# A change to a kernel

A Trainium2 kernel in raw Bass. Each change is traced through the code before it is run; then its result is given, and at the end why.

## The inputs

From the reference program:

~~~python
D_MODEL = 1024
BATCH = 1
SEQ = 512
DEPTH = 1
D_RNN = D_MODEL
RNN_BLOCKS = 16
RNN_BLOCK_W = D_RNN // RNN_BLOCKS
CONV_W = 4
LRU_C = 8.0
HEAD_DIM = 64
N_Q_HEADS = D_MODEL // HEAD_DIM
N_KV_HEADS = 4
GQA_GROUP = N_Q_HEADS // N_KV_HEADS
WINDOW = 128
ATTN_BLOCK = WINDOW
ROPE_THETA = 10000.0
Q_W = N_Q_HEADS * HEAD_DIM
KV_W = N_KV_HEADS * HEAD_DIM
D_FF = 4 * D_MODEL
PLE_DIM = 256
NORM_EPS = 1e-6
IN_WIDTHS = [D_RNN, D_RNN, Q_W, KV_W, KV_W, D_MODEL, D_MODEL]
IN_TOTAL = int(sum(IN_WIDTHS))
SPLIT_IDX = [int(v) for v in np.cumsum(IN_WIDTHS)[:-1]]
DEPTH_2 = 2
ROPE_THETA_2 = 500000.0
MAX_POS_OFFSET = 4096
A_HEAD_DIM = 64
A_HEADS = D_MODEL // (2 * A_HEAD_DIM)
A_ROT = A_HEAD_DIM // 4
A_PATTERNS = ((128, 1), (512, 4), (2048, 16))
B_HEADS = D_MODEL // 128
B_Q_LORA = 3 * D_MODEL // 8
B_KV_LORA = D_MODEL // 4
B_NOPE = 64
B_ROPE = 32
B_V = 64
C_HEAD_DIM = 64
C_HEADS = D_MODEL // (2 * C_HEAD_DIM)
C_ROT = C_HEAD_DIM // 4
CONV_WIDTH = 3
Q_BLOCK = 128
def setup_inputs(seed=0):
    out = dict(first_inputs(seed))
    for name, value in second_inputs(seed + 1).items():
        if name != "x":
            out[name + "_2"] = value
    return out
def setup_inputs(seed=0):
    import zlib
    import numpy as np
    out = dict(_drawn_inputs(seed))
    spreads = {}
    factors = {'g_mix': 8.0,
     'conv_b': 3.671,
     'b_rg': 8.0,
     'b_ig': 8.0,
     'q_gain': 8.0,
     'k_gain': 8.0,
     'sinks': 25.058,
     'g_mlp': 3.841,
     'g_ple': 64.0,
     'ab_q_norm_2': 44.296,
     'ab_w_q_up_2': 4.503,
     'ab_kv_norm_2': 64.0,
     'c_subln_2': 26.367,
     'ffn_conv_b_2': 8.0}
    for name, (base, spread) in spreads.items():
        noise = np.random.default_rng([zlib.crc32(name.encode()), seed]).standard_normal(out[name].shape)
        drawn = base * np.exp(spread * noise) if base else spread * noise
        out[name] = __import__('jax').numpy.asarray(drawn.astype(out[name].dtype))
    for name, factor in factors.items():
        out[name] = (out[name] * factor).astype(out[name].dtype)
    return out
~~~

## The kernel

This version passes the check below. Parts that the changes do not touch are left out, as marked.

~~~python
import math
from contextlib import ExitStack
from dataclasses import dataclass
import numpy as np
import concourse.bass as bass
from concourse import mybir
ALU = mybir.AluOpType
ACT = mybir.ActivationFunctionType
AX = mybir.AxisListType
F32 = mybir.dt.float32
F32R = mybir.dt.float32r
I32 = mybir.dt.int32
P = 128
S = 512
D = 1024
KT = D // P
HD = 64
# ... lines 18 to 21 left out
PLE_KT = 2
# ... lines 23 to 70 left out
    def up(self, sem, *key, by=1):
        self.count[sem] += by
        if not self.writing:
            assert key not in self.value, key
            self.value[key] = (sem, self.count[sem])
            self.chunk_at[key] = self.chunk
        assert self.value[key] == (sem, self.count[sem]), key
        return self.sems[sem], by
    def at(self, *key):
        while key in self.alias:
# ... lines 81 to 86 left out
        for key in keys:
# ... lines 88 to 92 left out
    def then_inc(self, sem, by):
        return self
# ... lines 95 to 100 left out
    def activation(self, *a, **k):
        return self
# ... lines 103 to 106 left out
    def scalar_tensor_tensor(self, *a, **k):
        return self
# ... lines 109 to 122 left out
    def dma_start(self, *a, **k):
        return self
class Plan:
# ... lines 126 to 130 left out
    def add(self, kind, *key, **fields):
        self.steps.append(Step(kind, key, **fields))
    def take(self, home, *events):
        before = self.free.get(home, ())
        self.free[home] = events
        return before
# ... lines 137 to 144 left out
    def this_bank(self, b, *events):
        assert not self.bank_open[b]
        self.uses += 1
        self.bank_used[b] = self.uses
        return self.take(("bank", b), *events)
    def later(self, products, fn):
        self.due.append([products, fn])
# ... lines 152 to 154 left out
    def products(self, jobs, op, kts, operand, offset=0):
# ... lines 156 to 158 left out
        for i, kt in enumerate(kts):
            for job, (tag, name, nt, (b, before)) in enumerate(jobs):
                last = i == len(kts) - 1
# ... lines 162 to 185 left out
    def split(self, op, i, home, src, after, free, hi="act", lo="pool", rows=slice(0, P)):
        before = self.take(home, *free)
        self.add("split", op, i, buf=home, tmp=src, before=before, before_tmp=after, arg=(hi, lo, rows))
# ... lines 189 to 208 left out
def make_plan():
# ... lines 210 to 214 left out
    qk = [("qk", i) for i in range(4)]
    pt = [("pt", i) for i in range(3)]
    X = [("x", i) for i in range(8)]
    class Moment:
# ... lines 219 to 221 left out
        def square(self, src, after, tmps):
# ... lines 223 to 227 left out
            else:
                tmp = p.next_of(*tmps)
                before = p.take(tmp, ("accum", self.norm, k))
                p.add("square", self.norm, k, buf=tmp, tmp=src, before=before, before_tmp=after)
                p.add("accum", self.norm, k, buf=self.parts[i], tmp=tmp, before=self.ready[i],
                      before_tmp=(("square", self.norm, k),), arg=("dve", "pool")[i])
# ... lines 234 to 237 left out
        def root(self, got, scale, eps, per_head=False, out=None, frees=(), over=1, step=None):
# ... lines 239 to 242 left out
            p.add("root", self.norm, bank=b, buf=out or self.parts[0], tmp=self.parts[0], before=p.take(out, *frees) if out else (),
                  before_tmp=p.take(step, ("rstd", self.norm)) if step else (), arg=(scale, eps, over, step))
    def rms_norm(norm, dst, x_event, pair_free, rstd_free):
        mom = Moment(norm, [t[4], t[5]])
        def tile(k):
            tmp = p.next_of("norm_t", t[0:2])
# ... lines 249 to 257 left out
    def add_to_x(stage, n, b, tag, scale=1.0):
# ... lines 259 to 262 left out
    norm_tile, norm_square, norm_finish = rms_norm("mix", a, lambda k: ("load", f"x{k}"), mix_free, (("gate_a_in", 7),))
# ... lines 264 to 269 left out
    def rotate(key, src, src_after, dst_op, dst_i, dst_home, dst_free, matrix, s0, s1, first_bank=(0, 2)):
        b, before = p.bank(*first_bank, ("rot_sin", *key))
        p.add("rotate", *key, bank=b, buf=(src, s0, s1), before=src_after, before_bank=before,
              before_tmp=p.take(s0, ("rot_add", *key)) + p.take(s1, ("hi", dst_op, dst_i), ("lo", dst_op, dst_i)),
# ... lines 274 to 276 left out
    def head_values(key, src, src_after, parts, free):
        b, before = p.bank(0, 2, ("v_lo", *key, len(parts) - 1))
        p.add("head_values", *key, bank=b, buf=src, before=src_after, before_bank=before, arg=parts,
              before_tmp=sum((p.take(("vv", k), *free(k)) for k, _ in parts), ()))
        p.free[src] = p.free.get(src, ()) + (("v_turned", *key),)
    def qkv_first(g):
# ... lines 283 to 288 left out
        for kind, j in [("k", 0)] + [("q", j) for j in range(4)] + [("v", 0)]:
# ... lines 290 to 304 left out
            def norm(mom=mom, s=s, kind=kind, j=j, head=head):
                got = (2, p.this_bank(2, ("rstd" if kind == "k" else "log", mom.norm)))
                mom.root(got, 1.0 / HD, RMS_EPS, per_head=True, frees=(("head_scaled", *head),), step=m[5] if kind == "k" else None)
                def scale():
                    p.add("head_scale", *head, buf=s, tmp=mom.parts[0], before=(("rstd", mom.norm),))
                def turn():
                    dst = ("k1", g, qk[g % 2]) if kind == "k" else ("q", 4 * g + j, h[4 * g + j])
# ... lines 312 to 331 left out
    def window_values(g, i):
# ... lines 333 to 335 left out
        for step in range(width + 2):
            if step < width:
# ... lines 338 to 340 left out
                dst = p.next_of("pt", pt)
                p.split("pt1", key, dst, ("bank", b), (("turned1", *key),), (("pv1", *key),), lo="dve")
                moved.append(dst)
            if step >= 2:
                cb = step - 2
                before = p.this_bank(7, ("att_lo", g, n)) if par == 0 and cb == 0 else ()
                p.add("pv1", g, i, cb, buf=moved[cb], before_bank=before, first=par == 0 and cb == 0,
                      last=par == 1 and cb == width - 1)
# ... lines 349 to 452 left out
    norm_tile, norm_square, norm_finish = rms_norm("mlp", h, lambda k: ("x", "mix", k), (("tile", "w_up", 31),),
                                                   (("relu", 31),))
    def add_mixed(n, b):
        add_to_x("mix", n, b, "w_out")
        norm_tile(n)
# ... lines 458 to 474 stand in the diff
    for grp in range(n_grp):
        def squared_relu(j, b, grp=grp):
            s, u = p.next_of("ffn", t[0:4]), grp * KT + j
            p.add("relu", u, n=u, bank=b, buf=s, before=p.take(s, ("hi", f"up{grp}", j), ("lo", f"up{grp}", j)))
            p.split(f"up{grp}", j, a[j], s, (("relu2", u),), (("tile", f"w_down{grp}", 7),), lo="dve")
# ... lines 480 to 491 left out
    def project_p(layer, n_from, n_to):
        for n in range(n_from, n_to):
            got = p.bank(0, 6, ("ple_p", layer, n))
            tag = f"w_ple_proj{layer}"
            yield from p.products([(tag, tag, n, got)], f"p{layer}", list(range(PLE_KT)), qk[0:2])
            p.add("ple_p", layer, n, n=n, bank=got[0], buf=m[n], before=p.take(m[n], ("ple_mul", layer, n)))
            yield
    def embed(layer, src_op, src, dst_op, dst, dst_free, scaled):
        def gate(n, b):
            g = p.next_of("ple", t[0:2])
            p.add("ple", layer, n, n=n, bank=b, buf=g, before=p.take(g, ("x", f"ple{layer}", n)),
                  before_tmp=p.take(X[n]) + (p.x_now[n],), arg=scaled)
            p.x_now[n] = ("x", f"ple{layer}", n)
            if dst is not None:
                p.split(dst_op, n, dst[n], X[n], (("x", f"ple{layer}", n),), dst_free, lo="dve" if n % 2 else "pool")
                p.free[X[n]] = (("hi", dst_op, n), ("lo", dst_op, n))
# ... lines 508 to 514 stand in the diff
    embed(0, "ple", h, "ab", a, (("tile", "ab_latent", 5),), True)
    p.add("logs")
    def softmax_map(unit, q, k, rows, probs, turned, mask=False, second=False):
        waiting = None
        for qt in range(4):
            b = p.next_of("scores", [2, 3, 4])
            before = p.this_bank(b, ("masked" if mask else "exp", unit, qt))
# ... lines 522 to 533 left out
    def times_values(unit, units, probs, vv, first, last, room, bank_free):
        moved = []
        for ct in range(8):
            if ct < 4:
# ... lines 538 to 540 left out
                dst = room[ct]
                p.split("pt", key, dst, ("bank", b), (("turned", unit, ct),), (("pv", unit, ct),), lo="dve")
                moved.append(dst)
            else:
                c = ct - 4
                before = p.this_bank(7, *bank_free) if c == 0 and first else ()
                p.add("pv", unit, c, n=c, buf=moved[c], tmp=vv, before_bank=before, first=first and c == 0,
                      last=last and c == 3)
# ... lines 549 to 554 left out
        for kind in ("q", "k", "v"):
# ... lines 556 to 636 left out
    def latent_softmax(hh):
        return softmax_map(8 + hh, ("lat_q", hh, qk[2 * (hh % 2)]), ("lat_k", hh, qk[2 * (hh % 2) + 1]), slice(0, B_DIM),
# ... lines 639 to 646 left out
    for slot in range(n_ab + 3):
# ... lines 648 to 652 left out
        elif slot == n_a:
            p.flush()
            p.free["cos", 0], p.free["sin", 0] = (("rot_cos", "ab_", 3, "k"),), (("rot_sin", "ab_", 3, "k"),)
            rotary_tables("b", "freq_b", "sign_b", ("cos", 0), m[6], ("rstd", 0))
            p.add("logs")
            part, steps = latents(), latent_steps
        elif slot < n_a + 1 + B_HEADS:
            part, steps = qkv_latent(slot - n_a - 1), 2 * head_steps
            if slot == n_a + 1:
# ... lines 662 to 670 stand in the diff
        soft, vals = slot - 2, slot - 3
        softmax = None if not 0 <= soft < n_ab else mixture_softmax(soft) if soft < n_a else latent_softmax(soft - n_a)
        values = None if not 0 <= vals < n_ab else mixture_values(vals)
        weave((part, steps), (softmax, 4), (values, 12 if slot == n_ab + 2 else 8, 0.05))
        def values_of(i):
            return (("pv", i, 3),)
        if slot % 2 == 1 and slot < n_a:
            p.later(2, lambda u=slot // 2: head_values(("ab", 2 * u), m[6 + u % 2], (("turn_in", "ab_", u, "v"),), [(0, slice(0, HD))],
                                                       lambda k: values_of(2 * u)))
        if slot % 2 == 0 and 2 <= slot < n_a:
            p.later(2, lambda u=slot // 2 - 1: head_values(("ab", 2 * u + 1), m[6 + u % 2], (("turn_in", "ab_", u, "v"),), [(1, slice(HD, P))],
                                                           lambda k: values_of(2 * u + 1)))
        if slot == n_a:
            head_values(("ab", 7), m[7], (("turn_in", "ab_", 3, "v"),), [(1, slice(HD, P))], lambda k: values_of(7))
        if n_a < slot <= n_a + B_HEADS:
            j = slot - n_a - 1
            p.later(1, lambda j=j: head_values(("ab", 8 + j), m[2 + j % 2], (("kv_up_in", j),), [(j % 2, slice(HD, P))],
                                               lambda k: values_of(8 + j)))
    class TokenSums:
        def __init__(self, ln):
            self.ln, self.x = ln, []
        def tile(self, n, made):
# ... lines 693 to 698 left out
            p.add("ln_square", ln, n, n=n, buf=home, before=p.take(home, read), before_tmp=(made,))
            if n == 0:
                p.free[X[n]] = (("ln_square", ln, 0), ("x_sum", ln, 1))
            elif n < KT - 1:
                p.add("x_sum", ln, n, n=n, buf=t[0], before=p.take(t[0], ("totals", ln)) if n == 1 else (("x_sum", ln, n - 1),),
                      before_tmp=(self.x[0], made) if n == 1 else (made,))
                p.free[X[n]] = (("ln_square", ln, n), ("x_sum", ln, n))
            else:
                p.free[X[n]] = (("ln_square", ln, n), ("totals", ln))
                self.last = home
            if n > 1:
                p.add("square_sum", ln, n - 1, n=n - 1, buf=t[1], tmp=self.before)
# ... lines 711 to 717 stand in the diff
        filler = [(n, p.bank(0, 6, ("ple_p", layer, n))) for n in range(n_from, n_from + KT // 2)]
        def project(i):
            n, got = filler[i]
            run(p.products([(tag, tag, n, got)], f"p{layer}", list(range(PLE_KT)), qk[0:2]))
# ... lines 722 to 745 stand in the diff
            p.x_now[k] = ("x", ln, k)
            p.free[X[k]] = ()
# ... lines 748 to 754 stand in the diff
                p.add("logs")
            sums.tile(n, ("x", stage, n))
        for _, _, n, (b, _) in first:
            add(n, b)
# ... lines 759 to 761 left out
        layer_norm(ln, sums, layer + 1, 0, dst_op, dst, dst_free)
    def conv_ffn(layer, op, src, hidden, out_op, meanwhile=lambda: None):
        gate, up, down, stage = f"ffn_gate{layer}", f"ffn_up{layer}", f"ffn_down{layer}", f"ffn{layer}"
        def hidden_tile(grp, j, ft, b, up_bank):
# ... lines 766 to 769 left out
            p.split(f"hid{layer}{grp}", j, hidden[j], s, (("ffn_mul", layer, ft),), (("tile", f"{down}.{grp}", 7),), lo="dve")
        sums = TokenSums(f"ln_ffn{layer}")
        for grp, g0 in enumerate(range(0, FT2, KT)):
# ... lines 773 to 790 left out
            def add_down(n, b, grp=grp, g0=g0, final=final, step=step):
                add_to_x(step, n, b, f"{down}.{grp}", ALPHA if g0 == 0 else 1.0)
                if final:
                    if n == KT - 3:
                        p.add("logs")
                    sums.tile(n, ("x", step, n))
            p.outputs([(f"{down}.{grp}", down, n) for n in range(KT)], f"hid{layer}{grp}", list(range(g0, g0 + n_j)), hidden, add_down,
                      lambda n, step=step: (("x", step, n),))
            if g0 == 0:
                meanwhile()
# ... lines 801 to 812 stand in the diff
        b, before = p.bank(0, 2, ("lo", "c_vals", hh))
        p.add("turn_v", hh, n=hh, bank=b, buf=m[2], before_bank=before, before=(("turn_in", "c_", hh, "v"),))
        p.free[m[2]] = (("v_turned", "c", hh),)
        p.split("c_vals", hh, ("vv", hh % 2), ("bank", b), (("v_turned", "c", hh),), (("pv", ("c", hh), 3),), lo="dve")
    def diff_softmax(hh):
        q, k = ("c_q", hh, qk[2 * (hh % 2)]), ("c_k", hh, qk[2 * (hh % 2) + 1])
        probs = t[4 * (hh % 2):4 * (hh % 2) + 4]
        waiting = None
        for qt in range(4):
            banks, homes = [], []
            for c in range(2):
                unit = ("c", hh, c)
                b = p.next_of("scores", [2, 3, 4])
                banks.append((b, p.this_bank(b, ("exp", unit, qt))))
                home = probs[qt] if c == 0 else p.next_of("second", m[6:8])
                free = p.take(home, ("turned", ("c", hh), 3)) if c == 0 else p.take(home, ("probs", unit, qt))
                homes.append((home, free))
            p.add("scores2", hh, qt, n=qt, bank=banks[0][0], before_bank=banks[0][1], before=banks[1][1], arg=(q, k, banks[1][0]))
            for c in range(2):
                p.add("softmax", ("c", hh, c), qt, i=p.stat((("c", hh, c), qt)), bank=banks[c][0], buf=homes[c][0], before=homes[c][1])
            def normalise(qt=qt, homes=homes):
                for c in range(2):
                    unit = ("c", hh, c)
                    p.add("probs", unit, qt, n=qt, i=p.stat((unit, qt)), buf=(homes[c][0], probs[qt]), arg=c == 1)
# ... lines 837 to 842 left out
    def diff_values(hh):
# ... lines 844 to 849 left out
        def norm():
            mom.root(p.bank(5, 7, ("log", mom.norm)), 1.0 / P, LN_EPS, frees=(("sub_scaled", hh),))
            def scale():
                p.add("sub_scale", hh, n=hh, buf=m[4], tmp=m[5], before=(("rstd", mom.norm),))
                p.split("c_att", hh, a[hh], m[4], (("sub_scaled", hh),), (("tile", "c_w_out", 7),))
                p.free[m[4]] = (("hi", "c_att", hh), ("lo", "c_att", hh))
            p.later(5, scale)
        p.later(2, norm)
        yield
    for slot in range(C_HEADS + 2):
        if slot < C_HEADS:
# ... lines 861 to 869 stand in the diff
            steps = (KT - 1) * (ahead_1 + ahead_2) - KT
        weave((part, steps),
              (diff_softmax(slot - 1) if 0 <= slot - 1 < C_HEADS else None, 5),
              (diff_values(slot - 2) if 0 <= slot - 2 < C_HEADS else None, 14 if slot == C_HEADS + 1 else 9))
        if slot < C_HEADS:
            p.later(2, lambda hh=slot: diff_values_split(hh))
# ... lines 876 to 885 left out
def program(nc, ctx, dram, n_chunks):
    sb = lambda name, shape, dt=F32: ctx.enter_context(nc.sbuf_tensor(name, shape, dt))
# ... lines 888 to 890 left out
    x_sb = sb("x_resid", [P, KT, S])
# ... lines 892 to 905 left out
    psum = [ctx.enter_context(nc.psum_tensor(f"bank{i}", [P, S], F32)) for i in range(8)]
    ident, ones, ones_head, swap_half, swap_rot = (mats[:, i, :] for i in range(len(MATS)))
    SWAPS = {"swap_half": swap_half, "swap_rot": swap_rot}
    cos_t, sin_t, rstd = cos_sb[:, :], sin_sb[:, :], rstd_sb[:, :]
# ... lines 910 to 917 left out
    def col(name, i=0):
        return vec[:, VEC_AT[name] + i:VEC_AT[name] + i + 1]
# ... lines 920 to 923 left out
    def ap(home):
        name, i = home
        if name == "bank":
            return psum[i][:, :]
        tile = {"t": t_sb, "m": m_sb, "x": x_sb}.get(name)
        if tile is not None:
            return tile[:, i, :]
        return {"cos": cos_t, "sin": sin_t, "rstd": rstd}[name]
# ... lines 932 to 935 left out
        hi, lo = {"a": (a_hi, a_lo), "h": (h_hi, h_lo), "qk": (qk_hi, qk_lo), "pt": (pt_hi, pt_lo)}[name]
# ... lines 937 to 940 left out
    for name in ("mm_done", "act_rounded", "act_value", "w_rounded_act", "w_rounded_dve", "dve_rest", "dve_value",
# ... lines 942 to 944 left out
        events.sems[name] = ctx.enter_context(nc.semaphore(name))
    up = events.up
# ... lines 947 to 953 left out
        key = slot_after[x]
# ... lines 955 to 958 left out
    def tensor_program(q):
# ... lines 960 to 963 left out
        by = "act"
# ... lines 965 to 973 left out
        for s in steps:
# ... lines 975 to 1003 left out
            elif s.kind == "round_by":
                by = s.arg
# ... lines 1006 to 1093 left out
    def scalar_program(q):
# ... lines 1095 to 1110 left out
        for s in steps:
# ... lines 1112 to 1131 left out
            elif s.kind == "root":
                scale, eps, over, step = s.arg
# ... lines 1134 to 1165 left out
            elif s.kind == "convolve":
                n = s.n
                q.wait_ge(("xr", n), ("load", "vec"), *s.before_tmp)
                act.activation(t_sb[:, 6 + n % 2, :], t_sb[:, n % 2, :], ACT.Identity, bias=col("conv_b", n), scale=col("conv_w", 3 * KT + n)
                               ).then_inc(*up("act_value", "conv_0", n))
            elif s.kind == "gate":
                name, k = s.key
                q.wait_ge(("tile", name, k), *s.before)
                act.activation(ap(s.buf), bank, ACT.Sigmoid, bias=col("b_rg" if name == "w_rg" else "b_ig", k)).then_inc(*up("act_value", "gate", name, k))
            elif s.kind == "decay":
# ... lines 1176 to 1178 left out
                act.activation(t_sb[:, par, :], t_sb[:, 2 + par, :], ACT.Exp, scale=c_col).then_inc(*up("act_value", "rec_a", k))
            elif s.kind == "decay_root":
# ... lines 1181 to 1183 left out
                act.activation(gate_i[par], t_sb[:, 2 + par, :], ACT.Tanh, scale=c_col).then_inc(*up("act_value", "rec_t", k))
            elif s.kind == "input_scale":
# ... lines 1186 to 1188 left out
                act.activation(gl, gl, ACT.Gelu_apprx_tanh).then_inc(*up("act_value", "gelu", k))
                q.wait_ge(("rec_w", k))
                act.activation(r, r, ACT.Sqrt, scale=-1.0).then_inc(*up("act_value", "rec_s", k))
            elif s.kind == "gate_a":
                q.wait_ge(("gate_a_in", s.n))
                act.activation(t_sb[:, s.n, :], t_sb[:, s.n, :], ACT.Sigmoid).then_inc(*up("act_value", "gate_a", s.n))
            elif s.kind == "relu":
                q.wait_ge(("relu", s.n))
                act.activation(ap(s.buf), ap(s.buf), ACT.Square).then_inc(*up("act_value", "relu2", s.n))
            elif s.kind == "ple_p":
                layer, n = s.key
                q.wait_ge(("tile", f"w_ple_proj{layer}", n), *s.before)
                act.activation(ap(s.buf), bank, ACT.Copy).then_inc(*up("act_value", "ple_p", layer, n))
            elif s.kind == "ple":
                layer, n = s.key
                g = ap(s.buf)
                if s.arg:
                    q.wait_ge(("ple_in", layer, n))
                    act.activation(g, g, ACT.Sigmoid).then_inc(*up("act_value", "ple_gate", layer, n))
                else:
                    q.wait_ge(("tile", f"w_ple_gate{layer}", n), *s.before)
                    act.activation(g, bank, ACT.Sigmoid).then_inc(*up("act_value", "ple_gate", layer, n))
            elif s.kind == "scores" and s.arg[3]:
                st = stat(s.i)
                q.wait_ge(("masked", *s.key))
                act.activation(ap(s.buf), ap(s.buf), ACT.Exp, bias=st[:, 0:1], scale=-1.0, accum_out=st[:, 1:2]).then_inc(*up("act_value", "exp", *s.key))
            elif s.kind in ("scores", "softmax"):
                st = stat(s.i)
                q.wait_ge(("nmax", *s.key), *s.before)
                act.activation(ap(s.buf), bank, ACT.Exp, bias=st[:, 0:1], accum_out=st[:, 1:2]).then_inc(*up("act_value", "exp", *s.key))
            elif s.kind == "turn_in":
                prefix, n, kind = s.key
                q.wait_ge(("tile", prefix + kind, n), *s.before)
                act.activation(ap(s.buf), bank, ACT.Copy, scale=s.arg).then_inc(*up("act_value", "turn_in", *s.key))
            elif s.kind == "latent":
                q.wait_ge(("tile", "ab_latent", s.n), *s.before)
                act.activation(ap(s.buf), bank, ACT.Copy).then_inc(*up("act_value", "latent", s.n))
# ... lines 1226 to 1232 left out
            elif s.kind == "warm_root":
                act.activation(root_warm, eps_col(LN_EPS), ACT.Ln).then_inc(*up("act_value", "warm", *s.key))
            elif s.kind == "ln_square":
                q.wait_ge(*s.before, *s.before_tmp)
                act.activation(ap(s.buf), x_sb[:, s.n, :], ACT.Square).then_inc(*up("act_value", "ln_square", *s.key))
            elif s.kind == "ln_root":
# ... lines 1239 to 1245 stand in the diff
                act.activation(pair(s.buf)[0], x_sb[:, k, :], ACT.Identity, bias=col(f"{ln[:-1]}_b", int(ln[-1]) * KT + k)
                               ).then_inc(*up("act_rounded", "hi", s.arg, k))
            elif s.kind == "shift_ln":
                ln, k = s.key
                q.wait_ge(("lo", s.arg, k))
                act.activation(x_sb[:, k, :], x_sb[:, k, :], ACT.Identity, bias=col(f"{ln[:-1]}_b", int(ln[-1]) * KT + k)
                               ).then_inc(*up("act_value", "x", ln, k))
            elif s.kind == "ffn_conv":
                layer, ft = s.key
                q.wait_ge(("tile", f"ffn_gate{layer}", ft), *s.before)
                act.activation(ap(s.buf), bank, ACT.Identity, bias=col("ffn_conv_b", layer * FT2 + ft),
                               scale=col("ffn_conv_w", (layer * 3 + 1) * FT2 + ft)).then_inc(*up("act_value", "ffn_mid", layer, ft))
                q.wait_ge(("ffn_conv", layer, ft))
                act.activation(ap(s.buf), ap(s.buf), ACT.Gelu_apprx_tanh).then_inc(*up("act_value", "ffn_gelu", layer, ft))
            elif s.kind == "rotary":
                ang, n_, _ = s.buf
                q.wait_ge(("wrapped", *s.key), *s.before_tmp)
                act.activation(sin_t, ap(n_), ACT.Sin).then_inc(*up("act_value", "sin_raw", *s.key))
                q.wait_ge(("cos_angle", *s.key))
                act.activation(cos_t, ap(ang), ACT.Sin).then_inc(*up("act_value", "cos", *s.key))
            elif s.kind == "diff_lambda":
                q.wait_ge(("lam_done",))
                act.activation(lam2, lam2, ACT.Exp).then_inc(*up("act_value", "lam_exp"))
            elif s.kind == "diff_out":
                q.wait_ge(("pv", ("c", s.n), 3), *s.before)
                act.activation(ap(s.buf), psum[7][:, :], ACT.Copy).then_inc(*up("act_value", "diff_out", s.n))
    def vector_program(q):
# ... lines 1273 to 1285 left out
        for s in steps:
# ... lines 1287 to 1291 left out
            elif s.kind == "split":
# ... lines 1293 to 1295 left out
                if hi_by == "dve":
                    q.wait_ge(*s.before_tmp, *s.before)
                    dve.tensor_copy(hi[rows], ap(s.tmp)[rows]).then_inc(*up("dve_rest", "hi", op, i))
                if lo_by == "dve":
                    q.wait_ge(*s.before_tmp, *s.before, ("hi", op, i))
                    dve.tensor_tensor(lo[rows], ap(s.tmp)[rows], f32(hi[rows]), ALU.subtract).then_inc(*up("dve_rest", "lo", op, i))
            elif s.kind == "gain":
                norm, k = s.key
                gain = {"mix": "g_mix", "mlp": "g_mlp", "ple": "g_ple"}[norm]
                q.wait_ge(("load", "vec"), *s.before_tmp, *s.before)
                dve.tensor_scalar(ap(s.buf), x_sb[:, k, :], col(gain, k), None, ALU.mult).then_inc(*up("dve_value", "gain", norm, k))
            elif s.kind == "accum" and s.arg == "dve":
                q.wait_ge(*s.before, *s.before_tmp)
                dve.tensor_tensor(ap(s.buf), ap(s.buf), ap(s.tmp), ALU.add).then_inc(*up("dve_value", "accum", *s.key))
            elif s.kind == "root" and s.arg[3] is not None:
                scale, eps, over, _ = s.arg
                inv, tmp = ap(s.buf), ap(s.arg[3])
                q.wait_ge(("inverse", *s.key), *s.before_tmp)
                dve.scalar_tensor_tensor(tmp, bank, eps / scale, inv, ALU.add, ALU.mult).then_inc(*up("dve_value", "newton", *s.key))
# ... lines 1315 to 1457 left out
            elif s.kind == "ple":
                layer, n = s.key
                g = ap(s.buf)
                if s.arg:
                    q.wait_ge(("tile", f"w_ple_gate{layer}", n), ("rstd", "ple"), *s.before)
                    dve.tensor_tensor(g, bank, rstd, ALU.mult).then_inc(*up("dve_value", "ple_in", layer, n))
                q.wait_ge(("ple_p", layer, n), ("ple_gate", layer, n))
                dve.tensor_tensor(g, m_sb[:, n, :], g, ALU.mult).then_inc(*up("dve_value", "ple_mul", layer, n))
                q.wait_ge(("ple_mul", layer, n), *s.before_tmp)
                dve.tensor_tensor(x_sb[:, n, :], x_sb[:, n, :], g, ALU.add).then_inc(*up("dve_value", "x", f"ple{layer}", n))
            elif s.kind == "scores" and s.arg[3]:
                at = 3 * P - s.n * P
                q.wait_ge(("scores", *s.key), ("load", "mask", 1), *s.before)
# ... lines 1471 to 1490 left out
            elif s.kind == "gain_latent":
                q.wait_ge(("load", "vec"), *s.before)
                dve.tensor_scalar(ap(s.buf), ap(s.buf), col(*s.arg), None, ALU.mult).then_inc(*up("dve_value", "gain_latent", s.n))
            elif s.kind == "rotate_kpe":
                raw_k, scratch = ap(s.buf), ap(s.tmp)
                q.wait_ge(("sin", "b"), *s.before, *s.before_tmp)
# ... lines 1497 to 1501 left out
            elif s.kind == "root_table":
                q.wait_ge(*s.before, ("cos", "b"), ("sin", "b"))
                dve.tensor_tensor(rstd[PE_ROWS], rstd[PE_ROWS], cos_t[PE_ROWS], ALU.mult).then_inc(*up("dve_value", "root_cos"))
                dve.tensor_tensor(rstd[ROT_ROWS], rstd[ROT_ROWS], sin_t[ROT_ROWS], ALU.mult).then_inc(*up("dve_value", "root_table"))
            elif s.kind == "q_up":
                hh = s.n
                q.wait_ge(("tile", "ab_q_up", hh), ("root_table",), *s.before)
                dve.tensor_tensor(ap(s.buf), bank, rstd, ALU.mult).then_inc(*up("dve_value", "q_up_in", hh))
                q.wait_ge(("q_up_in", hh))
                dve.tensor_tensor(ap(s.buf)[PE_ROWS], ap(s.buf)[PE_ROWS], ap(s.buf)[ROT_ROWS], ALU.add).then_inc(*up("dve_value", "q_rot", hh))
            elif s.kind == "kv_up":
                q.wait_ge(("tile", "ab_kv_up", s.n), ("rstd", "kv_lat"), *s.before)
                dve.tensor_tensor(ap(s.buf), bank, m_sb[:, 7, :], ALU.mult).then_inc(*up("dve_value", "kv_up_in", s.n))
            elif s.kind == "square_sum":
# ... lines 1516 to 1519 left out
                dve.tensor_tensor(ap(s.buf), ap(s.buf), ap(s.tmp), ALU.add).then_inc(*up("dve_value", "square_sum", ln, n))
            elif s.kind == "center":
                q.wait_ge(("x_total", s.key[0]), *s.before)
                dve.scalar_tensor_tensor(x_sb[:, s.n, :], bank, -1.0 / D, x_sb[:, s.n, :], ALU.mult, ALU.add).then_inc(*up("dve_value", "centered", *s.key))
            elif s.kind == "ln_root":
                var, mean_bank = ap(s.buf), psum[s.i][:, :]
                q.wait_ge(("x_total", *s.key), *s.before)
                dve.tensor_scalar(var, mean_bank, 1.0 / D, None, ALU.mult).then_inc(*up("dve_value", "mean", *s.key))
                q.wait_ge(("mean", *s.key))
                dve.tensor_tensor(var, var, var, ALU.mult).then_inc(*up("dve_value", "mean_square", *s.key))
                q.wait_ge(("totals", *s.key), ("mean_square", *s.key))
                dve.scalar_tensor_tensor(var, bank, 1.0 / D, var, ALU.mult, ALU.subtract).then_inc(*up("dve_value", "var", *s.key))
# ... lines 1532 to 1538 stand in the diff
                hi, lo = pair(s.buf)
                q.wait_ge(("hi", s.arg, k))
                dve.scalar_tensor_tensor(lo, x_sb[:, k, :], col(f"{ln[:-1]}_b", int(ln[-1]) * KT + k), f32(hi), ALU.add, ALU.subtract
                                         ).then_inc(*up("dve_rest", "lo", s.arg, k))
            elif s.kind == "ffn_conv":
                layer, ft = s.key
                taps = [col("ffn_conv_w", (layer * 3 + i) * FT2 + ft) for i in range(3)]
# ... lines 1546 to 1554 left out
            elif s.kind == "rotary":
                key = s.key[0]
                ang, n_, pos = (ap(b) for b in s.buf)
                freq, sign = (col(c) for c in s.arg)
# ... lines 1559 to 1561 left out
                q.wait_ge(("load", "pos", key), *s.before_tmp)
                dve.tensor_copy(ang, pos.bitcast(I32)).then_inc(*up("dve_value", "angle", key))
                q.wait_ge(("angle", key), ("load", "vec"))
# ... lines 1565 to 1585 left out
            elif s.kind == "diff_lambda":
                lam_raw = ap(s.buf[0])[:, 0:4 * HD].rearrange("p (a b d) -> p a b d", a=2, b=2)
                prod = ap(s.buf[1])[:, 0:2 * HD].rearrange("p (a d) -> p a d", a=2)
                q.wait_ge(("load", "lambda"), *s.before)
                dve.tensor_tensor(prod, lam_raw[:, :, 0, :], lam_raw[:, :, 1, :], ALU.mult).then_inc(*up("dve_value", "lam_prod"))
                q.wait_ge(("lam_prod",))
                dve.tensor_reduce(lam2, prod, AX.X, ALU.add).then_inc(*up("dve_value", "lam_done"))
# ... lines 1593 to 1596 left out
                dve.tensor_scalar(subln, col("subln"), 1.0 - LAMBDA_INIT, None, ALU.mult).then_inc(*up("dve_value", "subln"))
            elif s.kind == "sub_scale":
                hh = s.n
                q.wait_ge(*s.before, ("square", ("sub", hh), 0), ("subln",))
                dve.scalar_tensor_tensor(ap(s.buf), ap(s.buf), subln, ap(s.tmp), ALU.mult, ALU.mult).then_inc(*up("dve_value", "sub_scaled", hh))
    def pool_program(q):
# ... lines 1603 to 1616 left out
        for s in steps:
# ... lines 1618 to 1627 left out
            elif s.kind == "split":
                op, i = s.key
                hi_by, lo_by, rows = s.arg
                if lo_by == "pool":
                    hi, lo = pair(s.buf)
                    q.wait_ge(*s.before_tmp, *s.before, ("hi", op, i))
                    pool.tensor_tensor(lo[rows], ap(s.tmp)[rows], f32(hi[rows]), ALU.subtract).then_inc(*up("pool_rest", "lo", op, i))
            elif s.kind == "accum" and s.arg == "pool":
                q.wait_ge(*s.before, *s.before_tmp)
                pool.tensor_tensor(ap(s.buf), ap(s.buf), ap(s.tmp), ALU.add).then_inc(*up("pool_value", "accum", *s.key))
            elif s.kind == "constants":
                for i, part in enumerate((v_hi, v_lo)):
                    for k in range(2):
                        pool.memset(f32(part[:, k, :, :])[:, :, (1 - k) * HD:(2 - k) * HD], 0.0).then_inc(
                            *(up("pool_value", "zero_v_part", i, k) if (i, k) != (1, 1) else up("pool_value", "zero_v")))
            elif s.kind == "rotate":
                src, s0, _ = s.buf
                table = [("load", "rope0")] if s.key[0] in (0, 1) else [("cos", "a" if s.key[0] == "ab_" else "c")]
                q.wait_ge(*s.before, *table, *s.before_tmp)
# ... lines 1647 to 1652 left out
            elif s.kind == "x_sum":
                ln, n = s.key
                q.wait_ge(*s.before, *s.before_tmp)
                pool.tensor_tensor(ap(s.buf), x_sb[:, 0, :] if n == 1 else ap(s.buf), x_sb[:, n, :], ALU.add).then_inc(*up("pool_value", "x_sum", ln, n))
    def sync_program(q):
        sp = q.engine
        chunk = [0]
        def load(x):
            if x >= RAW_SLOTS:
                q.wait_ge(("w_lo", x - RAW_SLOTS))
            sp.dma_start(raw[:, x % RAW_SLOTS, :], dram["weights"](x)).then_inc(*up(f"load_w{x % RAW_SLOTS}", "load_w", x, by=16))
        def load_until(c):
            while chunk[0] < n_chunks and (chunk[0] < RAW_SLOTS or chunk_free(chunk[0] - RAW_SLOTS, c)):
                load(chunk[0])
                chunk[0] += 1
        for x in range(RAW_SLOTS):
            load(x)
        chunk[0] = RAW_SLOTS
        sp.dma_start(mats[:, :, :], dram["mats"]).then_inc(*up("load_mats", "load", "mats", by=16))
        n_mm = 0
        for s in steps:
# ... lines 1674 to 1677 left out
            elif s.kind == "constants":
                sp.dma_start(cos_t, dram["rope1"][0]).then_inc(*up("load_rope0", "load", "rope0", by=16))
                sp.dma_start(sin_t, dram["rope1"][1]).then_inc(*up("load_rope1", "load", "rope1", by=16))
                sp.dma_start(band, dram["band"]).then_inc(*up("load_band", "load", "band", by=16))
                sp.dma_start(sinks, dram["sinks"]).then_inc(*up("load_sinks", "load", "sinks", by=16))
            elif s.kind == "load_p":
                layer, k = s.key
                q.wait_ge(*s.before)
                sp.dma_start(ap(s.buf), dram[f"p{layer}"][k * P:(k + 1) * P, :]).then_inc(*up("load_p", "load", f"p{layer}{k}", by=16))
            elif s.kind == "load_mask":
                q.wait_ge(*s.before)
                sp.dma_start(mask[:, 0:S], dram["mask"][3]).then_inc(*up("load_mask", "load", "mask", 0, by=16))
                sp.dma_start(mask[:, S:], dram["mask"][0][:, P:]).then_inc(*up("load_mask", "load", "mask", 1, by=16))
# ... lines 1691 to 1699 stand in the diff
        q.wait_ge(("stored", KT - 1))
    for writing in (False, True):
        events.begin(writing)
        tensor_program(Queue(nc.tensor if writing else Counting(), events))
# ... lines 1704 to 1708 left out
def build(nc, dram, n_chunks):
    with ExitStack() as ctx:
        return program(nc, ctx, dram, n_chunks)
def n_weight_tiles():
    first = KT * (2 * KT + 8 + 2 + 2 + 2 * KT) + 2 * KT + 3 * KT * KT + 2 * KT * D_FF1 // P + KT * KT + PLE_KT * KT
    mixer_ab = KT * (12 + QL + KVL + 1) + B_HEADS * (QL + KVL) + KT * KT
    mixer_c = KT * 3 * C_HEADS + KT * KT
    return first + mixer_ab + mixer_c + 2 * (3 * KT * FT2 + KT * KT + PLE_KT * KT)
def kernel(**inputs):
# ... lines 1718 to 1804 left out
    handle = {n: nc.dram_tensor("in_" + n, v.shape, mybir.dt.from_np(v.dtype), kind="ExternalInput").ap() for n, v in arrays.items()}
    weights = nc.dram_tensor("in_weights", (n_chunks, P, CHUNK_TILES * P), F32, kind="ExternalInput").ap()
    dram = dict(handle)
# ... lines 1808 to 1810 left out
        dram[n] = bass.AP(tensor=one.tensor, offset=one.offset, ap=[[0, P], [1, arrays[n].shape[1]]])
    dram["out"] = nc.dram_tensor("out", (D, S), F32, kind="ExternalOutput").ap()
# ... lines 1813 to 1822 left out
~~~

## The check

Each version is built for the chip and then run in the instruction-level simulator with its race detector on. The run must end, and the outputs must be finite and agree with the reference within bounds. A version can fail by a data race, a semaphore race, a deadlock, NaN or inf, wrong values, a read of memory that it has not written, or a refusal by the build. The simulator fills memory that was never written with NaN and refuses most reads of bytes that still belong to an earlier tile.

## Change 1, to the kernel above

~~~diff
--- before.py
+++ after.py
@@ -458,17 +458,20 @@
         norm_square(n)
     p.add("logs")
     p.outputs([("w_out", "w_out", n) for n in range(KT)], "merged", ALL_K, a, add_mixed, lambda n: (("x", "mix", n),))
-    p.later(3, norm_finish)
+    p.later(8, norm_finish)
     def rotary_tables(key, freq, sign, ang, n_, pos):
         cos_sin = p.take(("cos", 0)) + p.take(("sin", 0))
         p.add("rotary", key, buf=(ang, n_, pos), arg=(freq, sign), before=p.take(pos, ("angle", key)),
               before_tmp=p.take(ang, ("cos", key)) + p.take(n_, ("wrapped", key)) + cos_sin)
         p.free["cos", 0], p.free["sin", 0] = (("cos", key),), (("sin", key),)
-    def load_p(layer):
+    def load_p(layer, homes):
         for k in range(PLE_KT):
-            p.add("load_p", layer, k, n=k, buf=m[7], before=p.take(m[7], ("hi", f"p{layer}", k), ("lo", f"p{layer}", k)))
-            p.split(f"p{layer}", k, qk[k], m[7], (("load", f"p{layer}{k}"),), (("tile", f"w_ple_proj{layer}", 7),))
-    load_p(0)
+            p.add("load_p", layer, k, n=k, buf=homes[k], before=p.take(homes[k], ("hi", f"p{layer}", k), ("lo", f"p{layer}", k)))
+    def split_p(layer, homes):
+        for k in range(PLE_KT):
+            p.split(f"p{layer}", k, qk[k], homes[k], (("load", f"p{layer}{PLE_KT - 1}"),), (("tile", f"w_ple_proj{layer}", 7),))
+    load_p(0, m[6:8])
+    split_p(0, m[6:8])
     ple_tile, ple_square, ple_finish = rms_norm("ple", h, lambda k: ("x", "down3", k), (("tile", "w_ple_gate0", 7),),
                                                 (("ple_in", 0, 7),))
     n_grp = D_FF1 // D
@@ -508,7 +511,7 @@
         tag = f"w_ple_gate{layer}"
         p.outputs([(tag, tag, n) for n in range(KT)], src_op, ALL_K, src, gate,
                   lambda n: (("ple_in", layer, n),) if scaled else (("ple_gate", layer, n),))
-    p.later(3, ple_finish)
+    p.later(8, ple_finish)
     run(project_p(0, 0, KT))
     p.flush()
     p.add("load_mask", before=(("nmax1", 1, 7, 1, 1),))
@@ -662,9 +665,12 @@
                 part, steps = chained(norm_latents(), part), 3 * head_steps + 1
         elif slot == n_a + 1 + B_HEADS:
             p.flush()
+            load_p(1, m[0:2])
             jobs_1, steps_1 = outputs_ahead("ab_w_out", "ab_att", h, "mix0", 0, ahead_1, 0, 2)
             part, steps = some_of(steps_1, KT), KT
         else:
+            split_p(1, m[0:2])
+            p.add("load_lambda", buf=m[6], before=p.take(m[6], ("lam_prod",)))
             jobs_2, steps_2 = outputs_ahead("ab_w_out", "ab_att", h, "mix0", ahead_1, ahead_1 + ahead_2, 2, 5)
             part = chained(some_of(steps_1, (KT - 1) * ahead_1 - KT), some_of(steps_2, (KT - 1) * ahead_2))
             steps = (KT - 1) * (ahead_1 + ahead_2) - KT
@@ -711,7 +717,7 @@
             self.before = home
     def layer_norm(ln, sums, layer, n_from, op, dst, dst_free):
         p.add("totals", ln, bank=7, before_bank=p.this_bank(7, *(("centered", ln, k) for k in range(KT))), buf=(t[0], t[1]),
-              tmp=sums.last, before=p.this_bank(6, ("var", ln)), before_tmp=(sums.x[KT - 1],))
+              tmp=sums.last, before=p.this_bank(6, ("scaled", ln, KT - 1)), before_tmp=(sums.x[KT - 1],))
         def center(k):
             p.add("center", ln, k, n=k, bank=7, before=p.take(X[k]) + (p.x_now[k],))
         tag = f"w_ple_proj{layer}"
@@ -722,24 +728,19 @@
         def evacuate(i):
             n, got = filler[i]
             p.add("ple_p", layer, n, n=n, bank=got[0], buf=m[n], before=p.take(m[n], ("ple_mul", layer, n)))
-        p.add("ln_root", ln, bank=6, i=7, buf=t[6], before=p.take(t[6], *(("scaled", ln, k) for k in range(KT))))
-        center(0)
-        center(1)
-        center(2)
-        project(0)
-        project(1)
-        evacuate(0)
-        evacuate(1)
-        project(2)
-        project(3)
+        p.add("ln_root", ln, bank=6, i=7, buf=t[6], before=p.take(t[6], ("rstd", ln)))
+        for k in range(3):
+            center(k)
+        for i in range(KT // 2):
+            project(i)
         for k in range(KT):
-            p.add("scale_ln", ln, k, n=k, tmp=t[6], buf=dst[k], before=p.take(dst[k], *dst_free), arg=op)
-            if k + 3 < KT:
-                center(k + 3)
+            p.add("scale_ln", ln, k, n=k, bank=6, buf=dst[k], before=p.take(dst[k], *dst_free), arg=op)
+            if k < KT // 2:
+                evacuate(k)
             if k > 0:
                 p.add("rest_ln", ln, k - 1, n=k - 1, buf=dst[k - 1], arg=op)
-            if k in (0, 1):
-                evacuate(k + 2)
+                if k + 2 < KT:
+                    center(k + 2)
         p.add("rest_ln", ln, KT - 1, n=KT - 1, buf=dst[KT - 1], arg=op)
         for k in range(KT):
             p.add("shift_ln", ln, k, n=k, arg=op)
@@ -748,7 +749,6 @@
     def project_norm(name, layer, op, src, dst_op, dst, dst_free, first):
         stage, ln = f"mix{layer}", f"ln_mix{layer}"
         sums = TokenSums(ln)
-        load_p(layer + 1)
         def add(n, b):
             add_to_x(stage, n, b, name, ALPHA)
             if n == KT - 3:
@@ -801,12 +801,12 @@
         layer_norm(sums.ln, sums, layer + 1, KT // 2, out_op, src, (("tile", f"w_ple_gate{layer + 1}", 7),))
     run(steps_1)
     run(steps_2)
+    p.add("diff_lambda", buf=(m[6], m[7]), before=p.take(m[7], ("lam_done",)))
     p.free["cos", 0], p.free["sin", 0] = (("root_table",),), (("root_table",),)
     project_norm("ab_w_out", 0, "ab_att", h, "ffn_in0", a, (("tile", "ffn_up0", FT2 - 1),), jobs_1 + jobs_2)
     conv_ffn(0, "ffn_in0", a, h, "ple_in1", lambda: rotary_tables("c", "freq_ac", "sign_ac", t[6], m[6], m[7]))
     embed(1, "ple_in1", a, "c", h, (("tile", "c_v", 7),), False)
     p.add("logs")
-    p.add("diff_lambda", buf=(m[6], m[7]), before=p.take(m[6], ("lam_done",)) + p.take(m[7], ("lam_done",)))
     def qkv_diff(hh):
         yield from qkv_of("c_", hh, "c", h, qk[2 * (hh % 2):2 * (hh % 2) + 2], (("scores", ("c", hh, 1), 3),), m[2], m[3], lambda: ("rstd", 0))
     def diff_values_split(hh):
@@ -861,9 +861,11 @@
             part, steps = qkv_diff(slot), 3 * KT
         elif slot == C_HEADS:
             p.flush()
+            load_p(2, m[0:2])
             jobs_1, steps_1 = outputs_ahead("c_w_out", "c_att", a, "mix1", 0, ahead_1, 0, 2)
             part, steps = some_of(steps_1, KT), KT
         else:
+            split_p(2, m[0:2])
             jobs_2, steps_2 = outputs_ahead("c_w_out", "c_att", a, "mix1", ahead_1, ahead_1 + ahead_2, 2, 5)
             part = chained(some_of(steps_1, (KT - 2) * ahead_1 - KT), some_of(steps_2, (KT - 2) * ahead_2),
                            some_of(steps_1, ahead_1), some_of(steps_2, ahead_2))
@@ -1239,7 +1241,7 @@
                 q.wait_ge(("var", *s.key))
                 act.activation(ap(s.buf), ap(s.buf), ACT.Ln, bias=eps_col(LN_EPS)).then_inc(*up("act_value", "log", *s.key))
                 q.wait_ge(("log", *s.key))
-                act.activation(ap(s.buf), ap(s.buf), ACT.Exp, scale=-0.5).then_inc(*up("act_value", "rstd", *s.key))
+                act.activation(bank, ap(s.buf), ACT.Exp, scale=-0.5).then_inc(*up("act_value", "rstd", *s.key))
             elif s.kind == "scale_ln":
                 ln, k = s.key
                 q.wait_ge(("scaled", ln, k), *s.before)
@@ -1532,7 +1534,7 @@
             elif s.kind == "scale_ln":
                 ln, k = s.key
                 q.wait_ge(("rstd", ln), ("centered", ln, k))
-                dve.scalar_tensor_tensor(x_sb[:, k, :], x_sb[:, k, :], col(f"{ln[:-1]}_g", int(ln[-1]) * KT + k), ap(s.tmp), ALU.mult, ALU.mult
+                dve.scalar_tensor_tensor(x_sb[:, k, :], x_sb[:, k, :], col(f"{ln[:-1]}_g", int(ln[-1]) * KT + k), bank, ALU.mult, ALU.mult
                                          ).then_inc(*up("dve_value", "scaled", ln, k))
             elif s.kind == "rest_ln":
                 ln, k = s.key
@@ -1691,9 +1693,9 @@
             elif s.kind == "rotary":
                 q.wait_ge(*s.before)
                 sp.dma_start(ap(s.buf[2]).bitcast(I32), dram["positions"]).then_inc(*up("load_pos", "load", "pos", s.key[0], by=16))
-            elif s.kind == "diff_lambda":
+            elif s.kind == "load_lambda":
                 q.wait_ge(*s.before)
-                sp.dma_start(ap(s.buf[0])[:, 0:4 * HD], dram["c_lambda"]).then_inc(*up("load_lambda", "load", "lambda", by=16))
+                sp.dma_start(ap(s.buf)[:, 0:4 * HD], dram["c_lambda"]).then_inc(*up("load_lambda", "load", "lambda", by=16))
         for k in range(KT):
             q.wait_ge(("x", "ple2", k))
             sp.dma_start(dram["out"][k * P:(k + 1) * P, :], x_sb[:, k, :]).then_inc(*up("stored", "stored", k, by=16))
~~~

### Trace

1. Hunks in order.
 - `norm_finish` is deferred by 8 products, formerly 3.
 - `load_p` now only issues DMAs, into two homes. The new `split_p` rounds into `qk[0:2]`. Layer 0 uses `m[6:8]`.
 - `ple_finish` is deferred by 8.
 - The last two slots of the first mixer loop get `load_p(1, m[0:2])`, then `split_p(1, …)` and `load_lambda` into `m[6]`.
 - `layer_norm`: bank 6 is held until `("scaled", ln, 7)`, `t[6]` only until `("rstd", ln)`. Centers, projections and evacuations are reordered.
 - `load_p` leaves `project_norm`.
 - `diff_lambda` moves earlier, and its DMA becomes `load_lambda`.
 - The last two slots of the C loop get `load_p(2)` and `split_p(2)`.
 - ACT writes rstd into bank 6, and `scale_ln` on DVE reads it there.
 - The SP branch is renamed.

2. Deferral by 8. `squared_relu` takes its value through a DVE step that would need the mlp rstd. Can it be planned before `norm_finish`, with part of the finish queued behind it? `p.later(products, fn)` counts products. One output over `ALL_K` has 8 products. The countdown body and `outputs` are left out, so whether the callback runs inside the eighth product is not printed. The printed lines show no cycle. For `ple_finish`, `run(project_p(0, 0, KT))` makes 8·2 = 16 products and `p.flush()` follows. `ple_p` waits for no rstd, so that one closes.

3. `load_p` with two DMAs in flight on one semaphore. Layer 0 records `p00` at 16 and `p01` at 32, layer 1 at 48 and 64, layer 2 at 80 and 96. The Trainium skill's DMA page warns that increments of concurrent DMAs mix, so a wait for 16 could pass with tile 0 incomplete. Does any split wait for 16? Both splits wait on `("load", f"p{layer}{PLE_KT - 1}")`, that is 32, 64 or 96. That value needs every increment of both copies, so both tiles have landed. Can layer 1 increments help meet the wait for 32? Its DMAs are issued after the `m[0:2]` waits, far behind layer 0's splits and the projections that consumed them. Closed.

4. Homes of p. `p.take(homes[k], ("hi", …), ("lo", …))` makes the next writer of the home wait for both readers. `split_p` is the only reader, with `src` equal to the same home. Hi comes from ACT and lo from Pool, the latter waiting for hi. For layer 0, `m[6]` and `m[7]` are next written by `ple_p` n = 6, 7, whose take returns those events. For layers 1 and 2, `m[0]` and `m[1]` are next taken by `evacuate(0)` and `evacuate(1)`, after the splits in plan order.

5. `qk[0:2]` in the last slots. `n_ab` is `n_a + B_HEADS`, as `soft < n_a` with `soft - n_a` and the last slots imply. At slot n_a+9 the softmax is head 7, on `qk[2]` and `qk[3]`. At slot n_a+10 there is no softmax. `qk[0:2]` belonged to head 6, and `split` takes the home's recorded free events. In the C loop head 7 again has `qk[2:4]` at slot 8, and `split_p(2)` runs at slot 9 behind `("scores", ("c", 6, 1), 3)`. The next writer after p1 is `qkv_diff(0)`, whose split takes `("tile", "w_ple_proj1", 7)`. Closed.

6. Could a step between `load_p` and `split_p` take `m[0]` or `m[1]` and wait for a hi that is queued later? `p.flush()` precedes both loads, so the deferred projection work is planned already. The remaining C work names `t`, `m[6:8]`, `m[4]`, `m[5]` and `m[2]`; `head_values` for latents uses `m[2]` and `m[3]`; `outputs_ahead` fills banks. The bodies of `times_values` and `mixture_values` are partly left out. The printed part uses `room` and `vv` pairs and bank 7. No printed line takes `m[0:2]` there.

7. `load_lambda` takes `m[6]` with `("lam_prod",)`, and `diff_lambda` takes only `m[7]`. Who writes `m[6]` before `lam_prod`? The SP DMA does, with key `("load", "lambda")`, and DVE waits on that key. The product reads `m[6]` and writes `m[7]`; `lam_done` reads only `m[7]`. So `lam_prod` is late enough for `m[6]`, and `lam_done` for `m[7]`. Old contents of `m[7]`, read by `kv_up`, are guarded by the take. Next users are `rotary_tables("c", …, t[6], m[6], m[7])`, through takes. Between slot n_a+10 and `diff_lambda` only the values of the last head and output products run, and the printed ones do not name `m[6]`. A taker there would deadlock, but none shows.

8. Bank 6, engine by engine. PE writes the sum of squares. DVE reads it in `("var", ln)`, after `("totals", ln)`. ACT waits for `var`, writes Ln to `t[6]`, waits for `log`, then writes Exp into `bank`, which is `bank=6` of the step. That write follows DVE's completed read through `var`. DVE then waits `("rstd", ln)` before each `scale_ln`. Does a PE write come in between? `this_bank(6, ("scaled", ln, KT - 1))` holds it, and the fillers ask for `p.bank(0, 6, …)`. The second number is exclusive: `bank(0, 2)` stands beside fixed use of bank 2, and `bank(5, 7)` beside bank 7. DVE executes scales 0 to 7 in order, so the last event covers all reads. No two engines meet on the bank.

9. Legality. ACT writes fp32 to PSUM, allowed by the PSUM page. `scale_ln` has `x_sb` in SBUF, a `[P,1]` column and one PSUM tensor. The skill permits one PSUM tensor input. The width is 512 fp32, one bank.

10. `t[6]` now frees at `("rstd", ln)`. The last access is Exp's read, whose completion raises that event. DVE no longer reads `t[6]`, so the shorter hold is right.

11. Centers by hand. 0, 1, 2 come before the loop. k=1 adds 3, k=2 adds 4, k=5 adds 7, and k=6 and k=7 add none. Scale 3 comes after center 3, and scale 7 after center 7. All eight bank 7 events exist. `rest_ln` k-1 follows scale k-1 as before. The nested `if` is inside `k > 0`, which is why k=0 adds none.

12. Evacuations. `project(0..3)` fills four banks allocated together up front, so no project needs another's evacuation. k = 0..3 each evacuate one, so every `ple_p` key is made once. ACT waits for `scaled k` first. DVE needs rstd and centers for it and, through the `rest_ln` steps queued before it, earlier hi roundings; rstd and those roundings are earlier on ACT. No cycle.

13. `diff_lambda` on ACT waits for `lam_done`, and DVE for the SP load, planned one slot earlier. SP's wait on `m[6]` concerns work already planned. SP's use of `load_until` around steps is left out; no printed line makes it wait for later chunks.

14. Weighing. The riskiest new access is ACT's Exp into bank 6 with eight DVE reads after it. It is closed by `("var")` before, `("rstd", ln)` for the reads and `("scaled", ln, KT - 1)` for reuse. The shared `load_p` semaphore is closed by waiting for the last tile. What remains open is unprinted: the firing point of the 8-product deferral, and a possible hidden taker of `m[0:2]` or `m[6]`, either of which would deadlock. The forecast is a pass.

Verdict before the run: it passes the check (chance of passing: 80 in 100).

### Result

The version passed the check. It also gave the right result on a Trainium2 chip.

## Why change 1 passed

A near version failed with a semaphore race:

~~~text
SemaphoreRace: Activation (I-12976) waits for semaphore $117 load_p >= 16, which can be met by SP (I-21333) (incremented it to 16) and also by SP (I-21336) (incremented it to 32): on hardware the wait may pass after either.
~~~

From that version to this one:

~~~diff
--- before.py
+++ after.py
@@ -470,5 +470,5 @@
     def split_p(layer, homes):
         for k in range(PLE_KT):
-            p.split(f"p{layer}", k, qk[k], homes[k], (("load", f"p{layer}{k}"),), (("tile", f"w_ple_proj{layer}", 7),))
+            p.split(f"p{layer}", k, qk[k], homes[k], (("load", f"p{layer}{PLE_KT - 1}"),), (("tile", f"w_ple_proj{layer}", 7),))
     load_p(0, m[6:8])
     split_p(0, m[6:8])
~~~

The place most easily broken is the `load_p` semaphore. Before the change both tiles used `m[7]`, and `p.take(m[7], ("hi", …), ("lo", …))` held the second DMA until the first tile had been rounded. A wait for 16 could then be met only by the first copy.

With `homes[k]` the two copies go to different buffers and both are issued before `split_p`, so they can be in flight together on one semaphore. The passing version waits in both splits on `("load", f"p{layer}{PLE_KT - 1}")`. That is 32, 64 or 96, a value that needs every increment of both copies.

The near version kept `f"p{layer}{k}"`, so tile 0 waited for 16. The message names that wait on Activation for `load_p >= 16`, which SP I-21333 or I-21336 can meet. The rule comes from the message. The DMA page agrees: two DMAs in flight on one semaphore mix their engine completions, and only the full count shows that the data landed.

The other new access, rstd in bank 6, is ordered by `("var", ln)`, by `("rstd", ln)` and by the hold until `("scaled", ln, KT - 1)`.

The trace in hindsight. The forecast was right, and step 3 decided it: it recorded 16 and 32, saw the mixing and closed it with the last tile's event. Step 2 left the firing point of the 8-product deferral open; steps 6 and 7 left open a hidden taker of `m[0:2]` or `m[6]`. The pass settles that none of these deadlocks in this build. Step 7's claim that the take guards the old `m[7]` read by `kv_up` rests on left-out registration. Step 8's exclusive upper bound of `p.bank` is inferred from neighbouring uses, since its body is left out.

To carry over. When a change gives serialized DMAs separate buffers but keeps one semaphore, recheck each wait: a count below the sum of all copies now in flight no longer identifies the first copy.
